# A change to a kernel

A Trainium2 kernel in Tile. Each change is traced through the code before it is run; then its result is given, and at the end why.

## The inputs

From the reference program:

~~~python
D_MODEL = 1024
BATCH = 1
SEQ = 1024
DEPTH = 1
DEC_BATCH = 1
DEC_SEQ = 64
PAST_LEN = 512
CHUNK = 64
N_META = 16
HEAD_DIM = 64
D_ATT = D_MODEL // 2
D_CONV = D_MODEL - D_ATT
N_HEADS = D_ATT // HEAD_DIM
N_KV = 2
GROUP = N_HEADS // N_KV
KV_DIM = N_KV * HEAD_DIM
WINDOW = 128
BAND_CHUNKS = -(-WINDOW // CHUNK) + 1
CONV_W = 31
RMS_EPS = 1e-6
LN_EPS = 1e-5
ATTN_SCALE = HEAD_DIM ** -0.5
SPLIT_IDX = [D_ATT, D_ATT + KV_DIM, D_ATT + 2 * KV_DIM, 2 * D_ATT + 2 * KV_DIM,
             2 * D_ATT + 2 * KV_DIM + 2 * D_CONV]
D_IN = 2 * D_ATT + 2 * KV_DIM + 3 * D_CONV
kernel_name = "hymba_swa_sink_conformer_conv_stream_step"
_drawn_inputs = setup_inputs
def setup_inputs(seed: int = 0) -> dict:
    key = jax.random.key(seed)
    ks = jax.random.split(key, 18)
    rows = min(WINDOW, PAST_LEN)
    f32 = jnp.float32
    nrm = lambda k, shp: jax.random.normal(k, shp, f32)
    return {
        "x_prompt": nrm(ks[0], (BATCH, SEQ, D_MODEL)),
        "x_sample": nrm(ks[1], (DEC_BATCH, DEC_SEQ, D_MODEL)),
        "cache_k": nrm(ks[2], (DEPTH, DEC_BATCH, rows, N_KV, HEAD_DIM)),
        "cache_v": nrm(ks[3], (DEPTH, DEC_BATCH, rows, N_KV, HEAD_DIM)),
        "state_conv": 0.5 * nrm(ks[4], (DEPTH, DEC_BATCH, CONV_W - 1, D_CONV)),
        "meta_tokens": nrm(ks[5], (N_META, D_MODEL)),
        "g_pre": 1.0 + 0.05 * nrm(ks[6], (DEPTH, D_MODEL)),
        "w_in": nrm(ks[7], (DEPTH, D_MODEL, D_IN)) * D_MODEL ** -0.5,
        "sinks": 0.5 * nrm(ks[8], (DEPTH, N_HEADS)),
        "g_att": 1.0 + 0.05 * nrm(ks[9], (DEPTH, D_ATT)),
        "conv_w": nrm(ks[10], (DEPTH, CONV_W, D_CONV)) * CONV_W ** -0.5,
        "ln_g": 1.0 + 0.05 * nrm(ks[11], (DEPTH, D_CONV)),
        "ln_b": 0.02 * nrm(ks[12], (DEPTH, D_CONV)),
        "w_pw": nrm(ks[13], (DEPTH, D_CONV, D_CONV)) * D_CONV ** -0.5,
        "g_conv": 1.0 + 0.05 * nrm(ks[14], (DEPTH, D_CONV)),
        "w_out": nrm(ks[15], (DEPTH, D_ATT + D_CONV, D_MODEL)) * (D_ATT + D_CONV) ** -0.5,
        "g_post": 1.0 + 0.05 * nrm(ks[16], (DEPTH, D_MODEL)),
    }
def setup_inputs(seed=0):
    import zlib
    import numpy as np
    out = dict(_drawn_inputs(seed))
    spreads = {}
    factors = {'sinks': 8.0, 'ln_b': 5.586}
    for name, (base, spread) in spreads.items():
        noise = np.random.default_rng([zlib.crc32(name.encode()), seed]).standard_normal(out[name].shape)
        drawn = base * np.exp(spread * noise) if base else spread * noise
        out[name] = __import__('jax').numpy.asarray(drawn.astype(out[name].dtype))
    for name, factor in factors.items():
        out[name] = (out[name] * factor).astype(out[name].dtype)
    return out
~~~

## The kernel

This version passes the check below.

~~~python
from contextlib import ExitStack, contextmanager
import numpy as np
import concourse.bass as bass
import concourse.tile as tile
from concourse import mybir
from concourse.masks import make_identity
from concourse._compat import with_exitstack
F32 = mybir.dt.float32
F32R = mybir.dt.float32r
AF = mybir.ActivationFunctionType
ALU = mybir.AluOpType
P = 128
D = 1024
SEQ = 1024
DEC = 64
META = 16
NTOK = SEQ + DEC + META
NQ = SEQ + DEC
KT = D // P
HD = 64
NH = 8
W = 31
LEFT = W - 1
UW = LEFT + SEQ + LEFT + DEC
HW = UW - LEFT
SOFF = SEQ + LEFT
CH = ((0, 384), (384, 768), (768, NTOK))
LNC = ((0, 280), (280, 560), (560, 840), (840, HW))
LNR = ((0, 384), (384, 768), (768, HW))
NCHUNK = SEQ // HD
MB = META + 2
PB = MB + 2 * HD
NKEY = 3 * HD + MB
RMS_EPS = 1e-6
LN_EPS = 1e-5
QT, AT, BT, GAT, GBT = 0, 4, 8, 12, 16
KM, VM = 20, 21
PW = 22
WORDER = [AT, BT, AT + 1, BT + 1, KM, AT + 2, BT + 2, VM, AT + 3, BT + 3] + [
    QT, QT + 1, QT + 2, QT + 3, GBT, GBT + 1, GBT + 2, GAT, GBT + 3, GAT + 1, GAT + 2, GAT + 3, PW, PW + 1]
@with_exitstack
def layer_kernel(ctx: ExitStack, tc: tile.TileContext, x, x_fm, w_in, w_pw, w_out, vec, g_post,
                 bias_in, cache_kT, cache_k, cache_v, stateT,
                 y_p, y_s, nk_p, nv_p, nc_p, nk_s, nv_s, nc_s):
    nc = tc.nc
    @contextmanager
    def prio(p):
        old = tc.cur_priority
        tc.cur_priority = p
        yield
        tc.cur_priority = old
    keep = tc.keep_in_program_order
    pinned = [True]
    class Engine:
        def __init__(self, engine):
            self.engine = engine
        def __getattr__(self, name):
            op = getattr(self.engine, name)
            def call(*a, **k):
                ins = op(*a, **k)
                return keep(ins) if pinned[0] else ins
            return call
    act, dve, pool = Engine(nc.scalar), Engine(nc.vector), Engine(nc.gpsimd)
    def mm(*a, **k):
        return tc.keep_in_program_order(nc.tensor.matmul(*a, **k))
    def tp(*a, **k):
        return tc.keep_in_program_order(nc.tensor.transpose(*a, **k))
    const = ctx.enter_context(tc.tile_pool(name="const", bufs=1))
    bigp = ctx.enter_context(tc.tile_pool(name="bigp", bufs=1))
    wp = ctx.enter_context(tc.tile_pool(name="wp", bufs=2))
    m4 = ctx.enter_context(tc.tile_pool(name="m4", bufs=2))
    sm = ctx.enter_context(tc.tile_pool(name="sm", bufs=2))
    psum = ctx.enter_context(tc.tile_pool(name="psum", bufs=1, space=bass.MemoryType.PSUM))
    def ps_tile(tag, bufs, name):
        return psum.tile([P, 512], F32, tag=tag, bufs=bufs, name=name)
    def chunks(ap):
        return ap.rearrange("p (c q) -> p c q", q=HD)
    def mm_ps(name):
        return ps_tile("mm", 3, name)
    def qtile(name, shape, dt=F32):
        return sm.tile(list(shape), dt, tag="qb", bufs=1, name=name)
    def any_ps(i, name):
        return ps_tile(*(("mm", 3), ("s", 2), ("pt", 2))[i % 3], name)
    def slot(tag, name, shape=(P, 1152), dt=F32):
        return m4.tile(list(shape), dt, tag=tag, bufs=4 if tag == "B" else 2, name=name)
    URG = -100000
    ident = const.tile([P, P], F32, name="ident")
    make_identity(nc, ident)
    ones_m = const.tile([P, P], F32, name="ones_m")
    dve.memset(ones_m, 1.0 / 512.0)
    small = const.tile([P, 21], F32, name="small")
    ra, rc = small[:, 0:9], small[:, 9:18]
    mhalf, zero, warm = (small[:, 18 + i:19 + i] for i in range(3))
    dve.memset(mhalf, -0.5)
    dve.memset(zero, 0.0)
    act.activation(warm, mhalf, AF.Sigmoid)
    vt = const.tile([P, 28 + 4 * W], F32, name="vec_t")
    bias = const.tile([P, 2, 4, NKEY], F32, name="bias")
    vE = const.tile([P, P], F32, name="vE")
    vO = const.tile([P, P], F32, name="vO")
    vtok = sm.tile([P, 9, P], F32, tag="vT", bufs=1, name="vtok")
    H = const.tile([P, 4, HW], F32, name="H")
    g_pre = vt[:, 0:8]
    g_ac = vt[:, 8:16]
    ln_g = vt[:, 16:20]
    ln_b = vt[:, 20:24]
    snk = vt[:, 24:28]
    def conv_w(i, j):
        return vt[:, 28 + i * W + j:29 + i * W + j]
    raws = {}
    halves = {}
    pre = {}
    def load_raw(p, parts=((0, KT),)):
        if p < len(WORDER) and (p not in raws or parts[0][0]):
            m = WORDER[p]
            src = w_in[m] if m < PW else w_pw[m - PW]
            if not parts[0][0]:
                raws[p] = wp.tile([P, KT, P], F32, tag="wraw", bufs=2, name=f"wraw{m}") if p != 2 else None
            for a, b in parts:
                if p == 2:
                    dst = halves[a] = sm.tile([P, 4, P], F32, tag="asq", bufs=2, name=f"wraw{m}_{a}")
                else:
                    dst = raws[p][:, a:b]
                nc.sync.dma_start(dst, src[:, a * P:b * P].rearrange("p (k c) -> p k c", c=P))
    def split_w(p, on_dve=False, dst=None, a=0, b=KT):
        m = WORDER[p]
        load_raw(p)
        if not a:
            pre[m] = dst or (wp.tile([P, KT, P], F32R, tag="whi", name=f"whi{m}"),
                             wp.tile([P, KT, P], F32R, tag="wlo", name=f"wlo{m}"))
        hi, lo = pre[m]
        raw, hi, lo = halves[a] if p == 2 else raws[p][:, a:b], hi[:, a:b], lo[:, a:b]
        if on_dve:
            dve.tensor_copy(hi, raw)
        else:
            act.activation(hi, raw, AF.Copy)
        pool.tensor_tensor(out=lo, in0=raw, in1=hi.bitcast(F32), op=ALU.subtract)
    def ahead(mi, n):
        p = WORDER.index(mi)
        if n == 0:
            load_raw(p + 2)
        if n == (0 if AT <= mi < BT else 2 if BT <= mi < GAT else 1):
            split_w(p + 1)
    KG = ((0, 3), (3, 6), (6, KT))
    xT = []
    xg = {}
    rbc = {}
    hoff = ((0, 0), (1344, 1344), (0, 384))
    rx = {}
    diag = {}
    xk = sm.tile([P, 1008], F32, tag="kT", bufs=1, name="xk")
    xs = sm.tile([P, 672], F32, tag="sq", bufs=1, name="xs")
    Hflat = H.rearrange("p a b -> p (a b)")
    def width(n):
        return CH[n][1] - CH[n][0]
    def load_x(n, g):
        w = width(n)
        a, b = KG[g]
        if g == 0:
            xT.append(bigp.tile([P, KT, 2, w], F32R, tag=f"big{n}", name=f"xT{n}"))
        t = slot(("T", "P", "B")[g], f"x{n}_{g}") if n < 2 else (xk, vtok.rearrange("p t c -> p (t c)"), xs)[g]
        xg[n, g] = t[:, :(b - a) * w].rearrange("p (k t) -> p k t", t=w)
        o = KT * CH[n][0]
        keep(nc.sync.dma_start(xg[n, g], x_fm[:, o + a * w:o + b * w].rearrange("p (k t) -> p k t", t=w)))
    def split_x(n, k):
        hi_x(n, k)
        lo_x(n, k)
    def hi_x(n, k):
        src = xg[n, k // 3][:, k % 3]
        hi = xT[n][:, k, 0, :]
        act.activation(hi, src, AF.Copy, scale=g_pre[:, k:k + 1])
    def lo_x(n, k):
        src = xg[n, k // 3][:, k % 3]
        hi, lo = xT[n][:, k, 0, :], xT[n][:, k, 1, :]
        dve.scalar_tensor_tensor(out=lo, in0=src, scalar=g_pre[:, k:k + 1], in1=hi.bitcast(F32),
                                 op0=ALU.mult, op1=ALU.subtract)
    def rstd_of(dst, ss, r, n):
        dve.tensor_scalar(out=ss[:r, 0:1], in0=ss[:r, 0:1], scalar1=1.0 / n, scalar2=RMS_EPS,
                                op0=ALU.mult, op1=ALU.add)
        pool.tensor_tensor(out=dst[:r], in0=ss[:r, 0:1], in1=mhalf[:r], op=ALU.pow)
    def sq_of(n, k):
        w = width(n)
        o = hoff[n][k // 4] + k * w
        return Hflat[:, o:o + w]
    def square_x(n, g):
        w = width(n)
        a, b = KG[g]
        for k0, k1 in ((a, b),) if n < 2 or g != 1 else ((a, a + 1), (a + 1, b)):
            o = hoff[n][k0 // 4]
            act.activation(Hflat[:, o + k0 * w:o + k1 * w],
                           xg[n, g][:, k0 - a:k1 - a].rearrange("p k t -> p (k t)"), AF.Square)
    def pair_x():
        pool.tensor_tensor(out=sq_of(0, 6), in0=sq_of(0, 6), in1=sq_of(0, 7), op=ALU.add)
    def sum_x(n):
        w = width(n)
        for h in (4, 2, 1):
            o = hoff[n][h // 4] + h * w
            pool.tensor_tensor(out=Hflat[:, :h * w], in0=Hflat[:, :h * w], in1=Hflat[:, o:o + h * w], op=ALU.add)
    def renorm(g):
        a, b = KG[g]
        xf = xg[0, g]
        for k in range(a, b):
            act.activation(xf[:, k - a], xf[:, k - a], AF.Copy, scale=g_pre[:, k:k + 1])
        pool.tensor_tensor(out=xf, in0=xf, in1=rbc[0].unsqueeze(1).broadcast_to([P, b - a, 384]), op=ALU.mult)
    def resplit(g):
        a, b = KG[g]
        xf = xg[0, g]
        hi, lo = xT[0][:, a:b, 0, :], xT[0][:, a:b, 1, :]
        act.activation(hi, xf, AF.Copy)
        pool.tensor_tensor(out=lo, in0=xf, in1=hi.bitcast(F32), op=ALU.subtract)
    def add_x(n, g):
        a, b = KG[g]
        if n == 0:
            b = min(b, 7)
        for k in range(max(a, 1), b):
            dve.tensor_tensor(out=sq_of(n, 0), in0=sq_of(n, 0), in1=sq_of(n, k), op=ALU.add)
    def x_tiles(n):
        w = width(n)
        return [(j, o, min(P, w - o)) for j, o in enumerate(range(0, w, P))]
    def stat_x(n):
        ps = ps_tile("pt", 2, f"xs{n}")
        r = rx[n] = sm.tile([P, 4], F32, tag="rln", bufs=2, name=f"rx{n}")
        dve.memset(r, 1.0)
        for j, o, w in x_tiles(n):
            mm(ps[:w, 2 * j:2 * j + 2], lhsT=sq_of(n, 0)[:, o:o + w], rhs=ones_m[:, 0:2], start=True, stop=True)
        for j, o, w in x_tiles(n):
            dve.tensor_scalar(out=r[:w, j:j + 1], in0=ps[:w, 2 * j:2 * j + 1], scalar1=512.0 / D,
                              scalar2=RMS_EPS, op0=ALU.mult, op1=ALU.add)
        pool.tensor_tensor(out=r[:, :3], in0=r[:, :3], in1=mhalf.broadcast_to([P, 3]), op=ALU.pow)
    def diag_x(n):
        r = rx[n]
        diag[n] = sm.tile([P, 384], F32, tag="gate", bufs=7, name=f"xd{n}")
        for j, o, w in x_tiles(n):
            dve.tensor_scalar(out=diag[n][:, o:o + w], in0=ident[:, :w], scalar1=r[:, j:j + 1],
                              scalar2=512.0, op0=ALU.mult, op1=ALU.mult)
    def bcast_x(n):
        w = width(n)
        ps = ps_tile("pt", 2, f"xr{n}")
        mm(ps[:, :w], lhsT=ones_m, rhs=diag[n][:, :w], start=True, stop=True)
        rbc[n] = ps[:, :w]
        if n == 0:
            rbc[n] = sm.tile([P, 384], F32, tag="gate", bufs=7, name="rbc")
            act.activation(rbc[n], ps[:, :w], AF.Copy)
    def scale_x(n, g):
        a, b = KG[g]
        dve.tensor_tensor(out=xg[n, g], in0=xg[n, g],
                          in1=rbc[n].unsqueeze(1).broadcast_to([P, b - a, width(n)]), op=ALU.mult)
    KS = [(k, s) for k in range(KT) for s in range(3)]
    SK = [(k, s) for k in range(KT) for s in range(2)] + [(k, 2) for k in range(KT)]
    HK = [(k, s) for k in range(KT) for s in (0, 2, 1)]
    def unit(mi, n, done, seq=None, ps=None):
        c0, c1 = CH[n]
        if mi not in (KM, VM) and not (AT <= mi < GAT):
            c1 = min(c1, NQ)
        wd = c1 - c0
        box = []
        first = seq is not None
        seq = seq or (KS if n else SK)
        def step(k, s):
            def go():
                if not box:
                    box.append(ps_tile(ps, 2, f"g{mi}_{n}") if ps else mm_ps(f"g{mi}_{n}"))
                    if not first:
                        ahead(mi, n)
                hi, lo = pre[mi]
                lw, part = ((hi, 0), (hi, 1), (lo, 0))[s]
                mm(box[0][:, :wd], lhsT=lw[:, k, :], rhs=xT[n][:, k, part, :wd],
                   start=((k, s) == seq[0]), stop=((k, s) == seq[-1]))
                if (k, s) == seq[-1]:
                    with prio(URG):
                        done(box[0], n, c0, c1)
            return go
        return [step(k, s) for k, s in seq]
    queue = []
    taps = []
    pace = [8.6, 0]
    def tick():
        if taps:
            pace[1] += 1
            if pace[1] >= pace[0]:
                pace[1] -= pace[0]
                f, j = taps.pop(0)
                f(j)
    def fill(k):
        for _ in range(min(k, len(queue))):
            queue.pop(0)()
            tick()
    def drain():
        fill(len(queue))
    def ucols(c0, c1):
        out = []
        for a, b, off in ((0, SEQ, LEFT), (SEQ, NQ, 2 * LEFT), (NQ, NTOK, LEFT - NTOK)):
            s, e = max(c0, a), min(c1, b)
            if s < e:
                out.append((s, e, s + off))
        return out
    us = {}
    late = []
    def ab_units(i, seqs=(None,) * 3, ps=None):
        out = []
        pas = {}
        def start():
            us[i] = u = slot("B", f"u{i}")
            dve.memset(u[:, 0:LEFT - META], 0.0)
            nc.sync.dma_start(u[:, LEFT + SEQ:LEFT + SEQ + LEFT], stateT[:, i, :])
        def done_a(ps, n, c0, c1):
            if n == 0:
                start()
            pas[n] = ps
        def done_b(pb, n, c0, c1):
            if n or i > 1:
                sg = new_sg(n)
                act.activation(sg[:, :c1 - c0], pb[:, :c1 - c0], AF.Sigmoid)
                glu(sg, n, c0, c1)
                return
            box = []
            def first():
                sg = new_sg(n)
                box.append(sg)
                dve.tensor_tensor(out=sg, in0=pb[:, :384], in1=rbc[0], op=ALU.mult)
                act.activation(sg, sg, AF.Sigmoid)
            def second():
                dve.tensor_tensor(out=box[0], in0=box[0], in1=rbc[0], op=ALU.mult)
                glu(box[0], n, c0, c1)
            late.extend((first, second))
        def new_sg(n):
            return sm.tile([P, 384], F32, tag="gate", bufs=7, name=f"sg{i}_{n}")
        def glu(sg, n, c0, c1):
            u = us[i]
            for s, e, o in ucols(c0, c1):
                dve.tensor_tensor(out=u[:, o:o + e - s], in0=pas[n][:, s - c0:e - c0],
                                        in1=sg[:, s - c0:e - c0], op=ALU.mult)
            if n == 2:
                conv(i)
        for n in range(3):
            out.append((unit(AT + i, n, done_a, seqs[n], None if n else ps),
                        unit(BT + i, n, done_b, seqs[n], None if n else ps)))
        return out
    def conv_outs(i):
        u = us[i]
        ps = ps_tile("pt", 2, f"uo{i}")
        tp(ps[:LEFT, 0:P], u[:, SEQ:SEQ + LEFT], ident)
        tp(ps[:LEFT, P:2 * P], u[:, UW - LEFT:UW], ident)
        so = sm.tile([P, 2 * P], F32, tag="gate", bufs=7, name=f"uso{i}")
        act.activation(so[:LEFT], ps[:LEFT, :2 * P], AF.Copy)
        nc.sync.dma_start(nc_p[:, i * P:(i + 1) * P], so[:LEFT, 0:P])
        nc.sync.dma_start(nc_s[:, i * P:(i + 1) * P], so[:LEFT, P:2 * P])
    def conv(i):
        u = us[i]
        h = H[:, i, :]
        def tap(j):
            if j == 0:
                keep(dve.tensor_scalar(out=h, in0=u[:, 0:HW], scalar1=conv_w(i, 0), scalar2=None,
                                             op0=ALU.mult))
            else:
                keep(dve.scalar_tensor_tensor(out=h, in0=u[:, j:j + HW], scalar=conv_w(i, j), in1=h,
                                                    op0=ALU.mult, op1=ALU.add))
        taps.extend([(tap, j) for j in range(W)])
    def gtile(name):
        return sm.tile([P, 384], F32, tag="gate", bufs=7, name=name)
    rln = {}
    def ln_pre(n):
        a, b = LNR[n]
        hc = H[:, :, a:b]
        t = sqc[:, a:b]
        dve.tensor_tensor(out=t, in0=hc[:, 0], in1=hc[:, 1], op=ALU.add)
        dve.tensor_tensor(out=t, in0=t, in1=hc[:, 2], op=ALU.add)
        dve.tensor_tensor(out=t, in0=t, in1=hc[:, 3], op=ALU.add)
    def ln_mean(n):
        a, b = LNR[n]
        w = b - a
        hc = H[:, :, a:b]
        mu = mm_ps(f"mu{n}")
        mm(mu[:, :w], lhsT=ones_m, rhs=sqc[:, a:b], start=True, stop=True)
        dve.tensor_tensor(out=hc, in0=hc, in1=mu[:, :w].unsqueeze(1).broadcast_to([P, 4, w]),
                                op=ALU.subtract)
        v = sqc[:, a:b]
        act.activation(v, hc[:, 0], AF.Square)
        for i in range(1, 4):
            q = gtile(f"vq{n}_{i}")[:, :w]
            act.activation(q, hc[:, i], AF.Square)
            pool.tensor_tensor(out=v, in0=v, in1=q, op=ALU.add)
    def ln_tiles(n):
        a, b = LNR[n]
        return [(j, o, min(P, b - a - o)) for j, o in enumerate(range(0, b - a, P))]
    def ln_var(n):
        a, b = LNR[n]
        ps = mm_ps(f"var{n}")
        r = rln[n] = sm.tile([P, 4], F32, tag="rln", bufs=2, name=f"rln{n}")
        dve.memset(r, 1.0)
        for j, o, w in ln_tiles(n):
            mm(ps[:w, 2 * j:2 * j + 2], lhsT=sqc[:, a + o:a + o + w], rhs=ones_m[:, 0:2], start=True, stop=True)
        for j, o, w in ln_tiles(n):
            dve.tensor_scalar(out=r[:w, j:j + 1], in0=ps[:w, 2 * j:2 * j + 1], scalar1=LN_EPS,
                                    scalar2=None, op0=ALU.add)
        nt = len(ln_tiles(n))
        pool.tensor_tensor(out=r[:, :nt], in0=r[:, :nt], in1=mhalf.broadcast_to([P, nt]), op=ALU.pow)
    def ln_diag(n):
        a, b = LNR[n]
        d = sqc[:, a:b]
        for j, o, wt in ln_tiles(n):
            dve.tensor_scalar(out=d[:, o:o + wt], in0=ident[:, :wt], scalar1=rln[n][:, j:j + 1],
                                    scalar2=512.0, op0=ALU.mult, op1=ALU.mult)
    def ln_scale(n):
        a, b = LNR[n]
        w = b - a
        hc = H[:, :, a:b]
        ps = mm_ps(f"rstd{n}")
        mm(ps[:, :w], lhsT=ones_m, rhs=sqc[:, a:b], start=True, stop=True)
        dve.tensor_tensor(out=hc, in0=hc, in1=ps[:, :w].unsqueeze(1).broadcast_to([P, 4, w]),
                                op=ALU.mult)
    def silu(n):
        a, b = LNC[n]
        for i in range(4):
            act.activation(H[:, i, a:b], H[:, i, a:b], AF.Silu, scale=ln_g[:, i:i + 1], bias=ln_b[:, i:i + 1])
    def split_z(n):
        a, b = LNC[n]
        w = b - a
        hc = H[:, :, a:b]
        zh = slot("T", f"zh{n}", (P, 4, 280), F32R)
        zl = slot("P", f"zl{n}", (P, 4, 280), F32R)
        dve.tensor_copy(zh[:, :, :w], hc)
        dve.tensor_tensor(out=zl[:, :, :w], in0=hc, in1=zh[:, :, :w].bitcast(F32), op=ALU.subtract)
        zs[n] = zh, zl
    def pointwise(n, m, wpw):
        a, b = LNC[n]
        w = b - a
        zh, zl = zs[n]
        hi, lo = wpw[m // 2]
        off = 4 * (m % 2)
        ps = any_ps(4 * n + m, f"pw{n}_{m}")
        for s, (lw, z) in enumerate(((hi, zh), (lo, zh), (hi, zl))):
            for k in range(4):
                mm(ps[:, :w], lhsT=lw[:, off + k, :], rhs=z[:, k, :w],
                   start=(k == 0 and s == 0), stop=(k == 3 and s == 2))
        with prio(URG):
            dve.tensor_tensor(out=H[:, m, a:b], in0=ps[:, :w], in1=gbs[m][:, a:b], op=ALU.mult)
            if m == 0:
                act.activation(sqc[:, a:b], ps[:, :w], AF.Square)
            else:
                t = sm.tile([P, 384], F32, tag="gate", bufs=7, name=f"csq{n}_{m}")
                act.activation(t[:, :w], ps[:, :w], AF.Square)
                pool.tensor_tensor(out=sqc[:, a:b], in0=sqc[:, a:b], in1=t[:, :w], op=ALU.add)
    def row_rstd(src, r, dst, name, ps):
        for o in range(0, P, r):
            mm(ps[o:o + r, 0:2], lhsT=src, rhs=ones_m[:, 0:2], start=True, stop=True)
        r = P
        t = sm.tile([P, 1], F32, tag="rr", bufs=2, name=name + "t")
        dve.tensor_scalar(out=t[:r], in0=ps[:r, 0:1], scalar1=RMS_EPS, scalar2=None,
                                op0=ALU.add)
        pool.tensor_tensor(out=dst[:r], in0=t[:r], in1=mhalf[:r], op=ALU.pow)
    asq = {}
    att = {}
    kqs = {}
    def split_keys():
        kx = sm.tile([P, 2, 4 * PB + NKEY], F32R, tag="sq", bufs=1, name="kx")
        ky = sm.tile([P, 2, 2 * HD + 4 * PB], F32R, tag="kT", bufs=1, name="ky")
        meta = kTb[:, NQ:NTOK]
        half = 4 * 2 * HD
        def pairs(t, a, lo, hi):
            return t[:, a:a + 4 * PB].rearrange("p (b w) -> p b w", w=PB)[:, :, lo:hi]
        for t, o, a, more in ((kx, 0, 0, ((4 * PB, kc), (4 * PB + 2 * HD, meta), (4 * PB + 2 * HD + MB, kTb[:, SEQ:NQ]))),
                              (ky, half, 2 * HD, ((0, kTb[:, half - 2 * HD:half]),))):
            hi, lo = t[:, 0], t[:, 1]
            todo = [(kTb[:, o:o + half].rearrange("p (b w) -> p b w", w=2 * HD),
                     *(pairs(u, a, MB, PB) for u in (hi, lo))),
                    (meta.unsqueeze(1).broadcast_to([P, 4, META]), *(pairs(u, a, 0, META) for u in (hi, lo)))]
            todo += [(src, *(u[:, c:c + src.shape[1]] for u in (hi, lo))) for c, src in more]
            for src, h, l in todo:
                act.activation(h, src, AF.Copy)
                dve.tensor_tensor(out=l, in0=src, in1=h.bitcast(F32), op=ALU.subtract)
            for u in (hi, lo):
                pool.tensor_copy(pairs(u, a, META, MB), zero.unsqueeze(1).broadcast_to([P, 4, 2]))
                if t is kx:
                    c = 4 * PB + 2 * HD + META
                    pool.tensor_copy(u[:, c:c + 2], zero.broadcast_to([P, 2]))
        return kx, ky
    def window(c):
        if c == NCHUNK:
            return kxy[0], 4 * PB, 0
        if c < 2:
            return kxy[0], 0, HD * (2 - c)
        o = PB * ((c - 2) // 2) + HD * (c % 2)
        return (kxy[0], o + MB, 0) if c < 8 else (kxy[1], o - 3 * PB, 0)
    def att_prep(c):
        qs = kqs[c] = sm.tile([P, 2, 4, HD], F32R, tag="qs", bufs=2, name=f"qs{c}")
        act.activation(qs[:, 0], qb[:, c], AF.Copy)
        dve.tensor_tensor(out=qs[:, 1], in0=qb[:, c], in1=qs[:, 0].bitcast(F32), op=ALU.subtract)
    def att_scores(c):
        kt, k0, lo = window(c)
        qs = kqs.pop(c)
        sps = [ps_tile("s", 2, f"s{c}_{g}") for g in range(2)]
        for j in range(2):
            for n, (kp, qp) in enumerate(((0, 0), (0, 1), (1, 0))):
                for g in range(2):
                    gs = slice(g * HD, (g + 1) * HD)
                    mm(sps[g][:, j * 256 + lo:j * 256 + NKEY],
                       lhsT=qs[gs, qp, 2 * j:2 * j + 2, :].rearrange("p t q -> p (t q)"),
                       rhs=kt[gs, kp, k0:k0 + NKEY - lo], start=n == 0, stop=n == 2)
        T = slot("T", f"T{c}", (P, 4, NKEY))
        st = sm.tile([P, 12], F32, tag="st", bufs=2, name=f"st{c}")
        att[c] = lo, T
        for j in range(2):
            for g in range(2):
                i = 2 * g + j
                keep(dve.tensor_tensor_reduce(
                    out=T[:, i, lo:], in0=sps[g][:, j * 256 + lo:j * 256 + NKEY],
                    in1=bias[:, c % 2, i, lo:], scale=-0.125, scalar=3.0e38, op0=ALU.add, op1=ALU.min,
                    accum_out=st[:, i:i + 1]))
        def exps():
            for i in (0, 2, 1, 3):
                act.activation(T[:, i, lo:], T[:, i, lo:], AF.Exp, scale=-1.0,
                               bias=st[:, i:i + 1], accum_out=st[:, 4 + i:5 + i])
        def norm():
            keep(dve.reciprocal(st[:, 8:12], st[:, 4:8]))
            for i in range(4):
                keep(dve.tensor_scalar(out=T[:, i, lo:], in0=T[:, i, lo:],
                                             scalar1=st[:, 8 + i:9 + i], scalar2=None, op0=ALU.mult))
        return exps, norm
    avs = {}
    def att_v(c):
        if c % 2 == 0:
            nc.sync.dma_start(vE[MB:MB + HD], vtok[:HD, c // 2])
            avs[c] = [(NKEY, vE)]
            if c:
                avs[c].insert(0, (2 * HD, vcache if c == NCHUNK else vtok[:, c // 2 - 1]))
        else:
            if c > 1:
                nc.sync.dma_start(vO[:HD], vtok[HD:, c // 2 - 1])
            avs[c] = [(HD + MB, vO if c > 1 else vE), (NKEY, vtok[:, c // 2])]
    def att_transpose(c):
        lo, T = att[c]
        pt = slot("P", f"PT{c}", (P, 2, 512))
        att[c] = []
        for n, (end, v) in enumerate(avs.pop(c)):
            k = end - lo
            ps = ps_tile("pt", 2, f"p{'ab'[n]}{c}")
            for i in range(4):
                tp(ps[:k, i * P:(i + 1) * P], T[:, i, lo:end], ident)
            if n == 0 or c == NCHUNK or c < 8:
                act.activation(pt[:k, n, :], ps[:k, :], AF.Copy)
            else:
                dve.tensor_copy(pt[:k, n, :], ps[:k, :])
            att[c].append((k, v, pt[:, n]))
            lo = end
    def att_values(c):
        sample = c == NCHUNK
        av = ps_tile("av", 1, f"av{c}")
        last = len(att[c]) - 1
        for n, (k, v, pt) in enumerate(att[c]):
            for g in range(2):
                mm(av[g * HD:(g + 1) * HD, :256], lhsT=v[:k, g * HD:(g + 1) * HD],
                   rhs=pt[:k, g * 256:(g + 1) * 256], start=n == 0, stop=n == last)
        av4 = av[:, :256].rearrange("p (t q) -> p t q", t=4)
        act.activation(qb[:, c], av4, AF.Copy)
        Tt = c // 2
        if Tt not in asq:
            asq[Tt] = sm.tile([P, 4, P], F32, tag="asq", bufs=2, name=f"asq{Tt}")
        o = (c % 2) * HD
        act.activation(asq[Tt][:, :, o:o + HD], qb[:, c], AF.Square)
        if c % 2 or sample:
            w = HD if sample else P
            s = asq[Tt]
            pool.tensor_tensor(out=s[:, 0:2, :w], in0=s[:, 0:2, :w], in1=s[:, 2:4, :w], op=ALU.add)
            pool.tensor_tensor(out=s[:, 0, :w], in0=s[:, 0, :w], in1=s[:, 1, :w], op=ALU.add)
    def att_stats(Tt):
        w = HD if Tt == 8 else P
        row_rstd(asq[Tt][:, 0, :w], w, ra[:, Tt:Tt + 1], f"ra{Tt}", mm_ps(f"ra{Tt}"))
    warm_ps = ps_tile("av", 1, "warm_ps")
    for _ in range(11):
        mm(warm_ps[:, :P], lhsT=ident, rhs=ident, start=True, stop=True)
    keep(nc.sync.dma_start(vt, vec))
    h1, h2 = (0, 4), (4, KT)
    load_x(0, 0)
    load_raw(0, [h1])
    load_raw(1, [h1])
    load_x(0, 1)
    load_raw(0, [h2])
    load_raw(1, [h2])
    load_x(0, 2)
    wq = qtile("wq", (P, 4, KT, P), F32R)
    split_x(0, 0)
    split_w(0, b=4)
    split_x(0, 1)
    split_w(1, True, b=4)
    split_x(0, 2)
    (a0, b0), (a1, b1) = ([list(u) for u in zip(*ab_units(i, (SK, KS, KS) if i else (SK, HK, HK), (None, "s")[i]))]
                          for i in range(2))
    def run(*units, at={}):
        for i, fs in enumerate(zip(*units)):
            for f in at.get(i, ()):
                f()
            for f in fs:
                f()
                tick()
    def call(f, *a, **k):
        return lambda: f(*a, **k)
    def by(u, m):
        return [lambda fs=u[i:i + m]: [f() for f in fs] for i in range(0, len(u), m)]
    S, N, L, H_, L_ = split_x, scale_x, call, hi_x, lo_x
    run(by(a0[0][:2 * KT], 2), by(b0[0][:2 * KT], 2), at={
        0: [L(square_x, 0, 0)],
        1: [L(add_x, 0, 0), L(S, 0, 3), L(S, 0, 4)],
        2: [L(split_w, 0, a=4), L(S, 0, 5), L(split_w, 1, True, a=4)],
        4: [L(S, 0, 6), L(S, 0, 7), L(square_x, 0, 1)],
        5: [L(square_x, 0, 2), L(load_raw, 2, [h1, h2]), L(load_x, 1, 0),
            L(load_x, 1, 1), L(load_x, 1, 2), L(load_raw, 3, [h1, h2]), L(add_x, 0, 1)],
        6: [L(pair_x)],
        7: [L(split_w, 2, dst=(wq[:, 0], wq[:, 1]), b=4), L(add_x, 0, 2)]})
    run(a0[0][2 * KT:])
    for g in range(3):
        load_x(2, g)
    run(b0[0][2 * KT:], at={
        3: [L(stat_x, 0)], 4: [L(split_w, 2, a=4), L(square_x, 1, 0), L(add_x, 1, 0)], 6: [L(square_x, 1, 1)]})
    run(a1[0], at={
        2: [L(square_x, 1, 2), L(diag_x, 0)],
        3: [L(add_x, 1, 1)],
        8: [L(bcast_x, 0), L(add_x, 1, 2), L(split_w, 3, dst=(wq[:, 2], wq[:, 3]), b=4)] + [L(square_x, 2, g) for g in range(3)],
        21: [L(stat_x, 1), late.pop(0), L(split_w, 3, a=4)],
        22: [L(diag_x, 1), late.pop(0)]})
    load_raw(4)
    load_raw(5)
    run(b1[0], at={
        0: [L(sum_x, 2)],
        8: [L(bcast_x, 1), L(N, 1, 0), L(H_, 1, 0), L(H_, 1, 1), L(N, 1, 1), L(L_, 1, 0), L(L_, 1, 1)],
        16: [L(S, 1, 2)]})
    run(by(a0[1], 3), by(b0[1], 3), at={
        0: [L(S, 1, 3), L(H_, 1, 4), L(H_, 1, 5), L(N, 1, 2), L(L_, 1, 4), L(L_, 1, 5)],
        1: [L(H_, 1, 6), L(H_, 1, 7)], 3: [L(stat_x, 2), L(L_, 1, 6), L(L_, 1, 7)], 4: [L(diag_x, 2)],
        5: [L(bcast_x, 2), L(N, 2, 0), L(S, 2, 0), L(S, 2, 1), L(N, 2, 1)]})
    run(by(a0[2], 3), by(b0[2], 3), at={
        0: [L(S, 2, 2), L(S, 2, 3)], 1: [L(S, 2, 4), L(S, 2, 5), L(renorm, 0)],
        2: [L(N, 2, 2), L(S, 2, 6), L(S, 2, 7)], 5: late, 7: [L(resplit, 0), L(renorm, 1)]})
    run(a1[1], at={4: [L(split_w, 4)], 12: [L(resplit, 1), L(renorm, 2)]})
    run(b1[1])
    run(a1[2], at={8: [L(resplit, 2)]})
    run(b1[2])
    qb = qtile("qb", (P, NCHUNK + 1, 4, HD))
    keep(nc.sync.dma_start(bias, bias_in))
    for i, o in enumerate((2 * HD, HD)):
        dve.tensor_scalar(out=bias[:, i, :, o + META:o + META + 1], in0=snk.unsqueeze(2), scalar1=8.0,
                                scalar2=None, op0=ALU.mult)
    pool.memset(vE, 0.0)
    pool.memset(vO, 0.0)
    kc = sm.tile([P, P], F32, tag="asq", bufs=2, name="kc")
    keep(nc.sync.dma_start(kc, cache_kT))
    vcache = sm.tile([P, P], F32, tag="gate", bufs=7, name="vcache")
    keep(nc.sync.dma_start(vcache, cache_v))
    keep(nc.sync.dma_start(nk_s[0:64], cache_k[64:128]))
    keep(nc.sync.dma_start(nv_s[0:64], cache_v[64:128]))
    def add_ab(i):
        pace[0] = 8.9
        for ua, ub in ab_units(i):
            queue.extend(ua + ub)
    def add_kv(mi, dst):
        pace[0] = 8.8
        for n in range(3):
            queue.extend(unit(mi, n, lambda ps, n, c0, c1: act.activation(
                dst[:, c0:c1], ps[:, :c1 - c0], AF.Copy)))
    def add_q(t):
        for n in range(3):
            queue.extend(unit(QT + t, n, lambda ps, n, c0, c1: act.activation(
                qb[:, c0 // HD:c1 // HD, t, :], chunks(ps[:, :c1 - c0]), AF.Copy)))
    gbs = {}
    def add_gb(t):
        def done(ps, n, c0, c1):
            if n == 0:
                gbs[t] = slot("B", f"gb{t}")
                pool.memset(gbs[t][:, SEQ:SOFF], 0.0)
            for s, e, o in ((c0, min(c1, SEQ), c0), (max(c0, SEQ), c1, SOFF)):
                if s < e:
                    act.activation(gbs[t][:, o:o + e - s], ps[:, s - c0:e - c0], AF.Copy)
        for n in range(3):
            queue.extend(unit(GBT + t, n, done))
    gas = []
    dve.tensor_scalar(out=g_ac[:, 0:4], in0=g_ac[:, 0:4], scalar1=0.5, scalar2=None, op0=ALU.mult)
    def gate_att(ready):
        for g in [g for g in gas if all(c in ready for c in range(g[2] // HD, g[3] // HD))]:
            gas.remove(g)
            t, n, c0, c1, gt = g
            dst = qb[:, c0 // HD:c1 // HD, t, :]
            pool.tensor_tensor(out=dst, in0=dst, in1=chunks(gt[:, :c1 - c0]), op=ALU.mult)
    def add_ga(t):
        def done(ps, n, c0, c1):
            gt = sm.tile([P, 384], F32, tag="gate", bufs=7, name=f"ga{t}_{n}")
            gt = gt[:, :c1 - c0]
            act.activation(gt, ps[:, :c1 - c0], AF.Tanh, scale=0.5)
            dve.scalar_tensor_tensor(out=gt, in0=gt, scalar=1.0, in1=ps[:, :c1 - c0], op0=ALU.add, op1=ALU.mult)
            gas.append((t, n, c0, c1, gt))
        for n in range(3):
            queue.extend(unit(GAT + t, n, done))
    kTb = slot("P", "kTb")
    add_kv(KM, kTb)
    fill(24)
    conv_outs(0)
    fill(36)
    conv_outs(1)
    drain()
    add_ab(2)
    drain()
    vfm = slot("T", "vfm")
    add_kv(VM, vfm)
    fill(60)
    conv_outs(2)
    drain()
    add_ab(3)
    fill(24)
    kxy = split_keys()
    for g in range(3):
        ps = ps_tile("pt", 2, f"vt{g}")
        for j in range(3):
            T = 3 * g + j
            r = P if T < 8 else NTOK - 8 * P
            tp(ps[:r, j * P:(j + 1) * P], vfm[:, T * P:T * P + r], ident)
        m = 3 if g < 2 else 2
        act.activation(vtok[:, 3 * g:3 * g + m], ps[:, :m * P].rearrange("p (t c) -> p t c", c=P), AF.Copy)
        if g == 2:
            act.activation(vtok[:r, 8], ps[:r, 2 * P:3 * P], AF.Copy)
    act.activation(vE[:META], vtok[HD:HD + META, 8], AF.Copy)
    act.activation(vO[HD:HD + META], vtok[HD:HD + META, 8], AF.Copy)
    ops_ = ps_tile("pt", 2, "ops")
    tp(ops_[:, 0:P], kTb[:, SEQ - P:SEQ], ident)
    tp(ops_[:HD, P:2 * P], kTb[:, SEQ:NQ], ident)
    so = slot("P", "kvo", (P, 2 * P))
    act.activation(so[:, 0:P], ops_[:, 0:P], AF.Copy)
    act.activation(so[:HD, P:], ops_[:HD, P:2 * P], AF.Copy)
    nc.sync.dma_start(nk_p, so[:, 0:P])
    nc.sync.dma_start(nk_s[64:128], so[:HD, P:])
    nc.sync.dma_start(nv_p, vtok[:, 7])
    nc.sync.dma_start(nv_s[64:128], vtok[:HD, 8])
    drain()
    pace[0] = 8.8
    for t in range(4):
        add_q(t)
    fill(60)
    conv_outs(3)
    drain()
    for add, t in ((add_gb, 0), (add_gb, 1), (add_gb, 2), (add_ga, 0), (add_gb, 3), (add_ga, 1),
                   (add_ga, 2), (add_ga, 3)):
        add(t)
    order = [NCHUNK] + list(range(NCHUNK))
    pace[0] = 12
    fill(8)
    att_prep(order[0])
    att_v(order[0])
    fill(16)
    L0, GATE, REST = 11, (12,14,16), 72
    for i in range(max(len(order) + 1, L0 + 7)):
        left = len(order) + 1 - i
        quota = (max(24, -(-(len(queue) - REST) // left)) if i else 48) if left > 0 else 26
        n = i - L0
        if i == 2:
            pace[0] = 7.5
        if i < len(order):
            exps, norm = att_scores(order[i])
        if i + 1 < len(order):
            att_prep(order[i + 1])
        fill((32 if i == 1 else 4) if left > 0 else 0)
        if 0 < i <= len(order):
            att_transpose(order[i - 1])
        if i < len(order):
            exps()
        if i in GATE:
            gate_att(order[:i - 1])
        fill(8 if left > 0 else 4)
        if n == 0:
            while taps:
                f, j = taps.pop(0)
                f(j)
            sqc = sm.tile([P, HW], F32, tag="sq", bufs=1, name="sqc")
        for step, at in ((ln_pre, (0,1,3)), (ln_diag, (2, 4, 6))):
            if n in at:
                step(at.index(n))
        if i < len(order):
            norm()
        fill(8 if left > 0 else 4)
        if 0 < i <= len(order):
            att_values(order[i - 1])
        if 0 < i < len(order):
            att_v(order[i])
        if i == len(order):
            split_w(len(WORDER) - 1, on_dve=True, dst=[sm.tile([P, KT, P], F32R, tag=t, bufs=1, name=f"w1{t}")
                                          for t in ("kT", "vT")])
        if 3 <= i < len(order) + 3:
            c = order[i - 3]
            if c % 2 or c == NCHUNK:
                att_stats(c // 2)
        for step, d in ((ln_mean, 0), (ln_var, 1), (ln_scale, 2)):
            if n - d in (0, 2, 4):
                fill(2)
                step((n - d) // 2)
        fill((quota - 20 if left > 0 else 8) - (2 if 0 <= n <= 6 else 0))
    def gb_silu(i):
        act.activation(gbs[i][:, :HW], gbs[i][:, :HW], AF.Silu)
    WO = [4, 5, 6, 7, 0, 1, 2, 3]
    wo = {}
    wos = {}
    wraws = {}
    def wo_parts(i):
        if 3 * (i // 3) == i:
            n = min(3, KT - i)
            wo[i] = bigp.tile([P, n, 2, D], F32R, tag=f"big{i // 3}", name=f"wo{i}")
        k = WO[i]
        t = wo[3 * (i // 3)]
        wos[k] = (t[:, i % 3, 0, :], t[:, i % 3, 1, :])
    def wo_load(i):
        m = 2 if i in (2, 5) else 1
        wraws[i] = [wp.tile([P, D], F32, tag="wraw", bufs=2, name=f"woraw{i}") if m == 1 else
                    sm.tile([P, D // 2], F32, tag="qs", bufs=2, name=f"woraw{i}_{h}") for h in range(m)]
        for h, raw in enumerate(wraws[i]):
            nc.sync.dma_start(raw, w_out[WO[i], :, h * D // m:(h + 1) * D // m])
    def wo_hi(i):
        k = WO[i]
        wo_parts(i)
        m = len(wraws[i])
        for h, raw in enumerate(wraws[i]):
            hi = wos[k][0][:, h * D // m:(h + 1) * D // m]
            act.activation(hi, raw, AF.Copy, scale=g_ac[:, k:k + 1])
    def wo_lo(i):
        k = WO[i]
        m = len(wraws[i])
        for h, raw in enumerate(wraws[i]):
            hi, lo = (t[:, h * D // m:(h + 1) * D // m] for t in wos[k])
            dve.scalar_tensor_tensor(out=lo, in0=raw, scalar=g_ac[:, k:k + 1],
                                     in1=hi.bitcast(F32), op0=ALU.mult, op1=ALU.subtract)
        if i + 3 < KT:
            wo_load(i + 3)
    def merge_views(T):
        r = P if T < 8 else HD
        h0 = T * P if T < 8 else SOFF
        mh, ml = mrg[T]
        for half in range(2):
            d = mh[:, 4 * half:4 * half + 4, :r]
            dl = ml[:, 4 * half:4 * half + 4, :r]
            if half:
                src = H[:, :, h0:h0 + r]
            else:
                src = qb[:, 2 * T:2 * T + r // HD].rearrange("p c t q -> p t c q")
                d = d.rearrange("p t (c q) -> p t c q", q=HD)
                dl = dl.rearrange("p t (c q) -> p t c q", q=HD)
            yield src, d, dl
    def merge_hi(T):
        mh = wp.tile([P, KT, P], F32R, tag="whi", name=f"mh{T}")
        ml = wp.tile([P, KT, P], F32R, tag="wlo", name=f"ml{T}") if T < 8 else mh[:, :, HD:]
        mrg[T] = mh, ml
        for src, d, dl in merge_views(T):
            act.activation(d, src, AF.Copy)
    def merge_lo(T):
        for src, d, dl in merge_views(T):
            dve.tensor_tensor(out=dl, in0=src, in1=d.bitcast(F32), op=ALU.subtract)
    rcs = set()
    def rc_rstd(T):
        if T in rcs:
            return
        rcs.add(T)
        r = P if T < 8 else HD
        h0 = T * P if T < 8 else SOFF
        row_rstd(sqc[:, h0:h0 + r], r, rc[:, T:T + 1], f"rc{T}", ps_tile("av", 1, f"rc{T}"))
    zs = {}
    mrg = {}
    R0 = (12, 24, 24)
    for i, m in enumerate(R0):
        if i > 1:
            gate_att(order)
        if i < 2:
            silu(i)
            split_z(i)
        else:
            gb_silu(2 * i - 4)
            gb_silu(2 * i - 3)
        fill(m)
    for i in range(2 * len(R0) - 4, 4):
        gb_silu(i)
    gate_att(order)
    drain()
    gate_att(order)
    for i in range(3):
        wo_load(i)
    plan = "h0 h1,l0 l1,S2,z2 . h2 l2,S3 h3 h4,z3,M0,l3,h5 . . r0,n0 l4,l5 h6,h7 l6 l7 r1,M1,n1".split()
    tasks = dict(h=wo_hi, l=wo_lo, S=silu, z=split_z, M=merge_hi, n=merge_lo, r=rc_rstd)
    for n in range(4):
        for m in range(4):
            pointwise(n, m, [pre[PW], pre[PW + 1]])
            for c in plan[4 * n + m].split(","):
                if c != ".":
                    tasks[c[0]](int(c[1]))
    att_stats(7)
    pinned[0] = False
    gp = slot("B", "gpost", (P, D))
    nc.sync.dma_start(gp, g_post.broadcast_to([P, D]))
    def parts(T, mh, ml, half):
        steps = ((P, ml, 0), (P, mh, 1), (P, mh, 0)) if T < 8 else ((HD, mh, 1), (P, mh, 0))
        out = [(k, m, lw, wos[k][i]) for k in range(4 * half, 4 * half + 4) for m, lw, i in steps]
        out.insert(0, out.pop(len(steps) - 1))
        return [u + (i == 0, i == len(out) - 1) for i, u in enumerate(out)]
    ny = 0
    for T in (0, 1, 8, 2, 3, 4, 5, 6, 7):
        t0 = T * P
        r = P if T < 8 else HD
        if T not in mrg:
            merge_hi(T)
            merge_lo(T)
        mh, ml = mrg[T]
        xi = slot("T", f"xr{T}", (P, D))
        nc.sync.dma_start(xi[:r], x[t0:t0 + r])
        y = slot("B", f"y{T}", (P, D))
        junk = sm.tile([P, 512], F32, tag="asq", bufs=2, name=f"yj{T}")
        ss = sm.tile([P, 6], F32, tag="yss", bufs=3, name=f"yss{T}")
        cuts = [0, 512, 1024] if T < 7 or T == 8 else [0, 512, 768, 1024]
        for j, (j0, j1) in enumerate(zip(cuts, cuts[1:])):
            js = slice(j0, j1)
            for half in (1, 0):
                ps = any_ps(ny := ny + 1, f"y{T}_{j}_{half}")[:, :j1 - j0]
                for k, m, lw, rh, st, sp in parts(T, mh, ml, half):
                    mm(ps[:m], lhsT=lw[:, k, :m], rhs=rh[:, js], start=st, stop=sp)
                if T == 0 and j < 2 and half == 1:
                    rc_rstd(8 * j)
                if j == 1 and half == 0 and T < 7:
                    rc_rstd(T + 1)
                with prio(URG):
                    if half == 1:
                        act.activation(y[:, js], ps, AF.Copy, scale=rc[:, T:T + 1])
                    else:
                        dve.scalar_tensor_tensor(out=y[:, js], in0=ps, scalar=ra[:, T:T + 1],
                                                       in1=y[:, js], op0=ALU.mult, op1=ALU.add)
            if T == 8:
                act.activation(junk[:r], y[r:P, js], AF.Copy)
                dve.tensor_tensor(out=y[:r, js], in0=y[:r, js], in1=junk[:r], op=ALU.add)
            act.activation(junk[:r, :j1 - j0], y[:r, js], AF.Square, accum_out=ss[:r, j:j + 1])
            if j:
                dve.tensor_tensor(out=ss[:r, 0:1], in0=ss[:r, 0:1], in1=ss[:r, j:j + 1], op=ALU.add)
            pinned[0] = T == 7 and j1 == D
            if j1 == D:
                rstd_of(ss[:, 5:6], ss, r, D)
            dve.tensor_tensor(out=y[:r, js], in0=y[:r, js], in1=gp[:r, js], op=ALU.mult)
            pinned[0] = False
        o = slot("P", f"o{T}", (P, D))
        dst = y_p[t0:t0 + r] if T < 8 else y_s
        for j in range(1 if T < 7 else 2):
            js = slice(0, D) if T < 7 else slice(512 * j, 512 * j + 512)
            dve.scalar_tensor_tensor(out=o[:r, js], in0=y[:r, js], scalar=ss[:r, 5:6], in1=xi[:r, js],
                                           op0=ALU.mult, op1=ALU.add)
            nc.sync.dma_start(dst[:, js], o[:r, js])
_OUTS = [(1024, 1024), (64, 1024), (128, 128), (128, 128), (30, 512),
         (128, 128), (128, 128), (30, 512)]
_SHAPES = [(1, 1024, 1024), (1, 64, 1024), (1, 1, 128, 2, 64), (1, 1, 128, 2, 64),
           (1, 1, 30, 512), (1, 1, 128, 2, 64), (1, 1, 128, 2, 64), (1, 1, 30, 512)]
def _head_cols(base):
    return [np.r_[base + 64 * t:base + 64 * t + 64, base + 64 * (t + 4):base + 64 * (t + 4) + 64]
            for t in range(4)]
def _plain_cols(base, n):
    return [np.arange(base + 128 * i, base + 128 * (i + 1)) for i in range(n)]
def _layout(inputs):
    f = {k: np.asarray(v) for k, v in inputs.items()}
    x = np.concatenate([f["x_prompt"][0], f["x_sample"][0], f["meta_tokens"]], axis=0)
    w = f["w_in"][0].reshape(8, 128, -1)
    cols = (_head_cols(0) + _plain_cols(1280, 4) + _plain_cols(1792, 4) + _head_cols(768)
            + _plain_cols(2304, 4) + _plain_cols(512, 2))
    w_in = np.stack([w[:, :, c].transpose(1, 0, 2).reshape(128, 1024) for c in cols])
    hrow = np.concatenate(_head_cols(0))
    orow = np.concatenate([hrow, np.arange(512, 1024)])
    w_out = f["w_out"][0][orow].reshape(8, 128, 1024)
    pw = f["w_pw"][0].reshape(4, 128, 2, 2, 128)
    w_pw = pw.transpose(2, 1, 3, 0, 4).reshape(2, 128, 1024)
    fm = lambda a: a.reshape(-1, 128).T
    sinks = f["sinks"][0].reshape(4, 2)
    vec = np.concatenate([
        fm(f["g_pre"][0]), fm(f["g_att"][0][hrow]), fm(f["g_conv"][0]), fm(f["ln_g"][0]),
        fm(f["ln_b"][0]), np.repeat(sinks.T, 64, axis=0),
        f["conv_w"][0].reshape(31, 4, 128).transpose(2, 1, 0).reshape(128, 124)], axis=1)
    bias = np.zeros((2, 64, 2, 4, NKEY), np.float32)
    dist = np.abs(np.arange(64)[:, None] + 128 - np.arange(192)[None, :]).astype(np.float32)
    for v, m in enumerate((128, 64)):
        keys = np.r_[0:m, m + MB:NKEY]
        bias[:, :, v, :, m + MB - 1] = -1e30
        for i in range(4):
            for h2 in range(2):
                bias[h2, :, v, i, keys] = (-8.0 * 2.0 ** -(2 * i + h2 + 1) * dist).T
    st = f["state_conv"][0, 0].reshape(30, 4, 128).transpose(2, 1, 0)
    ck = f["cache_k"][0, 0].reshape(128, 128)
    cv = f["cache_v"][0, 0].reshape(128, 128)
    xk = x.T.reshape(KT, P, NTOK).transpose(1, 0, 2)
    x_fm = np.concatenate([xk[:, :, a:b].reshape(P, -1) for a, b in CH], axis=1)
    return [x, x_fm, w_in, w_pw, w_out, vec, f["g_post"].reshape(1, 1024),
            bias.reshape(128, 2, 4, NKEY), ck.T, ck, cv, st]
_IN_NAMES = ["x", "x_fm", "w_in", "w_pw", "w_out", "vec", "g_post", "bias", "cache_kT", "cache_k",
             "cache_v", "stateT"]
def kernel(**inputs):
    import concourse.bacc as _bacc
    from concourse.bass_utils import run_bass_kernel_spmd as _run
    nc = _bacc.Bacc("TRN2", target_bir_lowering=False, num_devices=1)
    arrays, args = {}, []
    for name, a in zip(_IN_NAMES, _layout(inputs)):
        a = np.ascontiguousarray(a)
        arrays[f"in_{name}_dram"] = a
        args.append(nc.dram_tensor(f"in_{name}_dram", a.shape, mybir.dt.from_np(a.dtype),
                                   kind="ExternalInput").ap())
    for i, shape in enumerate(_OUTS):
        args.append(nc.dram_tensor(f"out_{i}_dram", shape, F32, kind="ExternalOutput").ap())
    with tile.TileContext(nc) as tc:
        layer_kernel(tc, *args)
    r = _run(nc, [arrays], core_ids=[0])
    return tuple(np.asarray(r.results[0][f"out_{i}_dram"]).reshape(s) for i, s in enumerate(_SHAPES))
~~~

## The check

Each version is built for the chip and then run in the instruction-level simulator with its race detector on. The run must end, and the outputs must be finite and agree with the reference within bounds. A version can fail by a data race, a semaphore race, a deadlock, NaN or inf, wrong values, a read of memory that it has not written, or a refusal by the build. The simulator fills memory that was never written with NaN and refuses most reads of bytes that still belong to an earlier tile. Tile gives a tile its slot at its first write; tiles of one tag take their slots in the order in which the code first writes them, while other ready work may be reordered; a deadlock over slots is found when the kernel is built.

## Change 1, to the kernel above

~~~diff
--- before.py
+++ after.py
@@ -37,7 +37,7 @@
 KM, VM = 20, 21
 PW = 22
 WORDER = [AT, BT, AT + 1, BT + 1, KM, AT + 2, BT + 2, VM, AT + 3, BT + 3] + [
-    QT, QT + 1, QT + 2, QT + 3, GBT, GBT + 1, GBT + 2, GAT, GBT + 3, GAT + 1, GAT + 2, GAT + 3, PW, PW + 1]
+    QT, QT + 1, QT + 2, QT + 3, GBT, GBT + 1, GBT + 2, GAT, GAT + 1, GBT + 3, GAT + 2, GAT + 3, PW, PW + 1]
 @with_exitstack
 def layer_kernel(ctx: ExitStack, tc: tile.TileContext, x, x_fm, w_in, w_pw, w_out, vec, g_post,
                  bias_in, cache_kT, cache_k, cache_v, stateT,
@@ -134,7 +134,7 @@
             dve.tensor_copy(hi, raw)
         else:
             act.activation(hi, raw, AF.Copy)
-        pool.tensor_tensor(out=lo, in0=raw, in1=hi.bitcast(F32), op=ALU.subtract)
+        dve.tensor_tensor(out=lo, in0=raw, in1=hi.bitcast(F32), op=ALU.subtract)
     def ahead(mi, n):
         p = WORDER.index(mi)
         if n == 0:
@@ -273,7 +273,7 @@
         return [step(k, s) for k, s in seq]
     queue = []
     taps = []
-    pace = [8.6, 0]
+    pace = [9.2, 0]
     def tick():
         if taps:
             pace[1] += 1
@@ -296,7 +296,7 @@
         return out
     us = {}
     late = []
-    def ab_units(i, seqs=(None,) * 3, ps=None):
+    def ab_units(i, seqs=(None,) * 3):
         out = []
         pas = {}
         def start():
@@ -333,8 +333,7 @@
             if n == 2:
                 conv(i)
         for n in range(3):
-            out.append((unit(AT + i, n, done_a, seqs[n], None if n else ps),
-                        unit(BT + i, n, done_b, seqs[n], None if n else ps)))
+            out.append((unit(AT + i, n, done_a, seqs[n]), unit(BT + i, n, done_b, seqs[n], "s")))
         return out
     def conv_outs(i):
         u = us[i]
@@ -584,7 +583,7 @@
     split_x(0, 1)
     split_w(1, True, b=4)
     split_x(0, 2)
-    (a0, b0), (a1, b1) = ([list(u) for u in zip(*ab_units(i, (SK, KS, KS) if i else (SK, HK, HK), (None, "s")[i]))]
+    (a0, b0), (a1, b1) = ([list(u) for u in zip(*ab_units(i, (SK, KS, KS) if i else (SK, HK, HK)))]
                           for i in range(2))
     def run(*units, at={}):
         for i, fs in enumerate(zip(*units)):
@@ -649,11 +648,11 @@
     keep(nc.sync.dma_start(nk_s[0:64], cache_k[64:128]))
     keep(nc.sync.dma_start(nv_s[0:64], cache_v[64:128]))
     def add_ab(i):
-        pace[0] = 8.9
+        pace[0] = 9.4
         for ua, ub in ab_units(i):
             queue.extend(ua + ub)
     def add_kv(mi, dst):
-        pace[0] = 8.8
+        pace[0] = 9.4
         for n in range(3):
             queue.extend(unit(mi, n, lambda ps, n, c0, c1: act.activation(
                 dst[:, c0:c1], ps[:, :c1 - c0], AF.Copy)))
@@ -729,22 +728,22 @@
     nc.sync.dma_start(nv_p, vtok[:, 7])
     nc.sync.dma_start(nv_s[64:128], vtok[:HD, 8])
     drain()
-    pace[0] = 8.8
+    pace[0] = 9.4
     for t in range(4):
         add_q(t)
     fill(60)
     conv_outs(3)
     drain()
-    for add, t in ((add_gb, 0), (add_gb, 1), (add_gb, 2), (add_ga, 0), (add_gb, 3), (add_ga, 1),
+    for add, t in ((add_gb, 0), (add_gb, 1), (add_gb, 2), (add_ga, 0), (add_ga, 1), (add_gb, 3),
                    (add_ga, 2), (add_ga, 3)):
         add(t)
     order = [NCHUNK] + list(range(NCHUNK))
-    pace[0] = 12
+    pace[0] = 10.0
     fill(8)
     att_prep(order[0])
     att_v(order[0])
     fill(16)
-    L0, GATE, REST = 11, (12,14,16), 72
+    L0, GATE, REST = 11, (9, 11, 12, 14, 16), 72
     for i in range(max(len(order) + 1, L0 + 7)):
         left = len(order) + 1 - i
         quota = (max(24, -(-(len(queue) - REST) // left)) if i else 48) if left > 0 else 26
~~~

### Trace

1. The hunks, in order.
 - `WORDER`: `GBT + 3` and `GAT + 1` trade indices 19 and 20.
 - `split_w`: the `lo` subtract moves from `pool` to `dve`. It touches raw, `whi`, `wlo` and the `wq` halves.
 - `pace` start goes from 8.6 to 9.2.
 - `ab_units` loses `ps`. Every A unit now takes PSUM tag "mm" (3 slots) and every B unit takes tag "s" (2 slots). Before, only AT+1 and BT+1 at n=0 were in "s".
 - The caller drops the argument.
 - `add_ab` pace 8.9 to 9.4, `add_kv` 8.8 to 9.4, q phase 8.8 to 9.4.
 - The gb/ga list swaps gb3 and ga1.
 - Attention start pace goes from 12 to 10.0.
 - `GATE` gains 9 and 11.

2. Does `WORDER` still match the order of use? Queue order becomes gb0, gb1, gb2, ga0, ga1, gb3, ga2, ga3. `WORDER` from index 14 reads GBT, GBT+1, GBT+2, GAT, GAT+1, GBT+3, GAT+2, GAT+3. They agree. In `ahead`, GAT is 12 and GBT is 16, so both kinds split the next weight at n == 1. At that point the matmuls of p-1 have been emitted, so one of the two `whi` slots frees. `load_raw(p + 2)` at n == 0 takes the raw slot of p, whose split was emitted during p-1. Closed.

3. The subtract on VectorE: operands are fp32 SBUF tiles with an F32R output, a form that `lo_x` and `split_z` use. `hi` is written just before, by `act` or `dve`. Could pinned `dve` wait for something emitted later? It waits for the raw DMA, for `hi`, and for the `wlo` slot, held by matmuls of weight p-1. For AT units the split comes at n == 0, after p-1 is finished. For BT units it comes at n == 2, after `ua` of n=2, since the queue is `ua + ub`. `split_w(4)` at step 4 of `run(a1[1])` needs AT or BT chunk-0 weights, whose last use is the preceding `a0[2]`/`b0[2]` run. Every wait points backwards. The raw slot's next DMA waits on this `dve` read, which Tile tracks. Closed.

4. PSUM "mm" in the prologue. First writes: g4_0, g5_0, g4_1, g4_2, g5_1, g5_2. g4_0 is held until `second` of i=0, at step 22 of `run(a1[0])`. The two `late.pop(0)` calls are evaluated when the dict is built, when `late` holds exactly the i=0 pair. g5_0 is held until `late` at step 5 of the `a0[2]`/`b0[2]` run. g4_1 is freed by the glu at the end of its own run. At most three are live: closed.

5. PSUM "s" in the prologue. First writes: g8_0, g9_0, g8_1, g8_2, g9_1, g9_2. g8_0's last read is `second`'s predecessor `first`, at step 21, before g9_0 finishes and before g8_1 begins. g9_0 stays held until `late`, at step 5 of the run in which g8_2 is first written at step 0. Does g8_2 need g9_0's slot? Under strict rotation it would (g8_0 slot 0, g9_0 slot 1, g8_1 slot 0, g8_2 slot 1), and the first matmul would wait on a `dve` read behind it.

6. Which rule holds is shown by tag "B" of the code that passes. `gp = slot("B", "gpost", ...)` is read in all nine T trips while nine `y` tiles go through the same 4-slot tag. Rotation would give the fourth `y` the slot of `gpost`, which later trips still read. So slots come from whatever is free. g8_2 takes g8_1's slot, freed by the `AF.Sigmoid` read in its `done_b`, emitted at the end of the previous run. Nothing that sigmoid depends on is emitted later. Closed; step 5's worry does not hold.

7. "s" later: `add_ab(2)` and `add_ab(3)` release each B tile at its own sigmoid, and the queue is drained before `att_scores` takes two "s" tiles. The bank total stays 3+2+2+1 = 8.

8. Taps against tag "B". gb3 is the fourth gb tile, so all of u0..u3 must be free at its `pool.memset`. If the last taps were emitted later on pinned `dve`, behind an op that waits for `act`, the result would be a cycle. Counting ticks:
 - From `conv(0)` to the end of `b1[2]`: 1 + 4*24 = 97 ticks. At 9.2 that is 10 taps, rest 5.
 - KM 72, AB 144, VM 72, AB 144, Q 288: 720 ticks. (5+720)/9.4 gives 77 taps, rest 1.2, 87 in total. `taps` never runs empty: conv 2 joins near tick 313, with about 33 done.
 - Pace 10: fill(8)+fill(16) = 24; i=0 gives 4+8+8+28 = 48; i=1 has quota 26 and gives 32+8+8+6 = 54. 126 ticks make 12 taps, rest 7.2, total 99.
 - Pace 7.5 from i=2: 25 taps need 187.5-7.2, about 181 ticks, so the last tap falls at queue element 307.

9. The gb dones at n=0 fall at elements 24, 96, 168 and, for gb3, 5*72+24 = 384. They need 31, 62, 93 and 124 taps. At 24 and 96 at least 87 are out; by 126 there are 99; by 307 all 124. gb3 has 77 elements to spare. `conv_outs(3)` is emitted in the q phase. Closed with numbers.

10. Tag "gate", 7 slots. Quota is 24 from i=2, so i=9 starts at 294, i=11 at 342, i=12 at 366, i=14 at about 416, i=16 at about 466. ga0 dones are at 240, 264, 288; ga1 at 312, 336, 360; ga2 at 456, 480, 504; ga3 at 528, 552, 576. The gate at i=9 frees ga0_0, at i=11 ga1_0, at i=14 ga0_1 and ga1_1, at i=16 ga2_0. The most held is 4 in the loop and 5 before `gate_att(order)` in the `R0` loop. The three `vq` tiles of `ln_mean` fit or wait on earlier pool adds. Closed.

11. Is gating at i=9 too early? `order[:8]` is 16, 0..6. n=0 tiles cover chunks 0..5, whose `att_values`, including the `asq` square of ungated `qb`, came by i=7. At i=11 `order[:10]` covers up to 8, so n=1 (6..11) stays. Each g is removed from `gas`, so none is applied twice. `qb[:, c]` has no further read before `merge_views`. Values unchanged.

12. `sqc` takes tag "sq" at i=11, after `while taps` and after `kx`'s last window, c=7. The final `split_w` to "kT"/"vT" at i=17 sits near element 510; `load_raw(25)` came at 505, as GAT+3 keeps its place. Closed.

13. No fault was found. The riskiest new access is g8_2's first write in "s" while g9_0 is still held; it closes by the free-slot rule that `gpost` demonstrates and by g8_1's sigmoid read. Second is gb3 against u3's taps, closed by 307 < 384. The forecast is a pass.

Verdict before the run: it passes the check (chance of passing: 90 in 100).

### Result

The version passed the check. It also gave the right result on a Trainium2 chip.

## Why change 1 passed

A near version deadlocked:

~~~text
DeadlockException: Deadlock detected!
Tile wraw15_2802 (needed by I-2803, InstDMACopy from kernel.py::124) is waiting for a slot of tag 'wraw' of pool 'wp' (bufs=2); all of that tag's slots are held by wraw13_2263, wraw14_2536.
Tile gb3_2619 (needed by I-2620, InstMemset from kernel.py::60) is waiting for a slot of tag 'B' of pool 'm4' (bufs=4); all of that tag's slots are held by gb0_1712, gb1_1862, gb2_2080, u3_1097.
Tile g19_2_2716 (needed by I-2717, InstMatmult from kernel.py::65) is waiting for a slot of tag 'mm' of pool 'psum' (bufs=3); all of that tag's slots are held by g19_0_2535, g19_1_2623, ra2_2640.
[cut]
~~~

From that version to this one:

~~~diff
--- before.py
+++ after.py
@@ -38,5 +38,5 @@
 PW = 22
 WORDER = [AT, BT, AT + 1, BT + 1, KM, AT + 2, BT + 2, VM, AT + 3, BT + 3] + [
-    QT, QT + 1, QT + 2, QT + 3, GBT, GBT + 1, GBT + 2, GAT, GBT + 3, GAT + 1, GAT + 2, GAT + 3, PW, PW + 1]
+    QT, QT + 1, QT + 2, QT + 3, GBT, GBT + 1, GBT + 2, GAT, GAT + 1, GBT + 3, GAT + 2, GAT + 3, PW, PW + 1]
 @with_exitstack
 def layer_kernel(ctx: ExitStack, tc: tile.TileContext, x, x_fm, w_in, w_pw, w_out, vec, g_post,
@@ -274,5 +274,5 @@
     queue = []
     taps = []
-    pace = [9.6, 0]
+    pace = [9.2, 0]
     def tick():
         if taps:
@@ -649,9 +649,9 @@
     keep(nc.sync.dma_start(nv_s[0:64], cache_v[64:128]))
     def add_ab(i):
-        pace[0] = 9.8
+        pace[0] = 9.4
         for ua, ub in ab_units(i):
             queue.extend(ua + ub)
     def add_kv(mi, dst):
-        pace[0] = 9.8
+        pace[0] = 9.4
         for n in range(3):
             queue.extend(unit(mi, n, lambda ps, n, c0, c1: act.activation(
@@ -729,5 +729,5 @@
     nc.sync.dma_start(nv_s[64:128], vtok[:HD, 8])
     drain()
-    pace[0] = 9.8
+    pace[0] = 9.4
     for t in range(4):
         add_q(t)
@@ -735,14 +735,14 @@
     conv_outs(3)
     drain()
-    for add, t in ((add_gb, 0), (add_gb, 1), (add_gb, 2), (add_ga, 0), (add_gb, 3), (add_ga, 1),
+    for add, t in ((add_gb, 0), (add_gb, 1), (add_gb, 2), (add_ga, 0), (add_ga, 1), (add_gb, 3),
                    (add_ga, 2), (add_ga, 3)):
         add(t)
     order = [NCHUNK] + list(range(NCHUNK))
-    pace[0] = 10
+    pace[0] = 10.0
     fill(8)
     att_prep(order[0])
     att_v(order[0])
     fill(16)
-    L0, GATE, REST = 11, (12,14,16), 72
+    L0, GATE, REST = 11, (9, 11, 12, 14, 16), 72
     for i in range(max(len(order) + 1, L0 + 7)):
         left = len(order) + 1 - i
~~~

The tight place is the fourth `gb` tile. Tag "B" has four slots, so `pool.memset(gbs[t][:, SEQ:SOFF], 0.0)` for gb3 can start only after the last conv tap has read u3. The pinned engines run in program order. The element after that memset is the first of gb3's n=1 unit, and its `ahead` emits `split_w`: an `act` copy behind the `act` copy into gb3, and a `dve` subtract that waits for it. A tap emitted later on `dve` stands behind that subtract, so the taps must come first.

In this version the taps end at queue element 307 and gb3 is first written at 5*72+24 = 384.

The near version puts gb3 at 4*72+24 = 312. Its slower paces (9.6, 9.8, then 10) leave 83 taps before the attention phase and 96 by element 126. The last tap then falls at 335, after the memset.

The message shows this: gb3 waits in tag 'B' with gb0, gb1, gb2 and u3 holding it. By the code, the `act` copy of g19_0 into gb3 cannot run, so g19_0 and g19_1 keep their 'mm' slots. The `split_w` emitted at element 313 has its `act` copy behind it, so wraw13 stays held and the `dve` subtract waits. The `dve` read of ra2 and the remaining taps stand behind that subtract, so ra2 keeps the third 'mm' slot, g19_2 finds none, and u3 is never released.

Both the swap of gb3 with ga1 and the faster paces add margin. By count either alone clears it, the paces by only five elements (not run).

The trace in hindsight. The forecast was right. Steps 8 and 9 decided it; their counts (10, 77, 87, 99, 307, 384) recount correctly. Step 1 is false in "trade indices 19 and 20": the entries are 18 and 19. Step 12 is false in "load_raw(25)": `WORDER` has 24 entries, and GAT+3 is index 21, so the call is `load_raw(23)`. Neither changes the finding. Step 13 ranked g8_2 first and gb3 second; the near run failed at gb3. Steps 5 and 6 settled the slot rule from `gpost`, and the pass agrees with it. The pass also agrees with the gate-tile count of step 10.

To carry over. When a change slows paced background work or reorders a filler queue, count the element at which the last reader of an old tile is emitted. Compare it with the element at which the next tile of that full tag is first written on an in-order engine.
